# A change to a kernel

A Trainium2 kernel in raw Bass. Each change is traced through the code before it is run; then its result is given, and at the end why.

## The inputs

From the reference program:

~~~python
D_MODEL = 2048
BATCH = 1
SEQ = 256
DEPTH = 2
MEM_LEN = 256
MEM_HEADS = 4
MEM_HEAD_DIM = 128
MEM_WIDTH = MEM_HEADS * MEM_HEAD_DIM
MIX_WIDTH = D_MODEL - MEM_WIDTH
POOL_WINDOWS = (2, 4, 8, 16)
N_POOL_GROUPS = len(POOL_WINDOWS)
POOL_GROUP_DIM = MIX_WIDTH // N_POOL_GROUPS
DIFF_HEADS = 12
DIFF_QK_DIM = 64
DIFF_V_DIM = 2 * DIFF_QK_DIM
ROPE_DIM = DIFF_QK_DIM // 4
ROPE_THETA = 500000.0
Q_BLOCK = 128
D_FF = 5632
CONV_WIDTH = 3
LN_EPS = 1e-5
RMS_EPS = 1e-6
DEEPNORM_ALPHA = (2.0 * DEPTH) ** 0.25
DEEPNORM_BETA = (8.0 * DEPTH) ** -0.25
N_POOL_LAYERS = (DEPTH + 1) // 2
N_DIFF_LAYERS = DEPTH // 2
POOL_IN_WIDTH = MIX_WIDTH + MEM_WIDTH
DIFF_IN_WIDTH = 3 * MIX_WIDTH + MEM_WIDTH
kernel_name = 'hybrid_pool_diffattn_deepnorm'
~~~

The reference program's inputs, by name, type and shape:

~~~text
x: float32 [1, 256, 2048]
mem: float32 [1, 256, 2048]
positions: int32 [1, 256]
pool_w_in: float32 [1, 2048, 2048]
pool_w: float32 [1, 4, 384, 384]
pool_scale: float32 [1, 1536]
diff_w_in: float32 [1, 2048, 5120]
diff_lambda_q1: float32 [1, 64]
diff_lambda_k1: float32 [1, 64]
diff_lambda_q2: float32 [1, 64]
diff_lambda_k2: float32 [1, 64]
diff_subln_g: float32 [1, 128]
mem_w_kv: float32 [2, 2048, 1024]
w_out: float32 [2, 2048, 2048]
ln1_g: float32 [2, 2048]
ln1_b: float32 [2, 2048]
ffn_w_up: float32 [2, 2048, 11264]
ffn_conv_w: float32 [2, 3, 11264]
ffn_conv_b: float32 [2, 11264]
ffn_w_down: float32 [2, 5632, 2048]
ln2_g: float32 [2, 2048]
ln2_b: float32 [2, 2048]
~~~

## The kernel

This version passes the check below. Parts that the changes do not touch are left out, as marked.

~~~python
import math
from contextlib import ExitStack
import numpy as np
import concourse.bass as bass
from concourse import mybir
F32 = mybir.dt.float32
F32R = mybir.dt.float32r
I32 = mybir.dt.int32
ALU = mybir.AluOpType
ACT = mybir.ActivationFunctionType
AX = mybir.AxisListType
P = 128
DEPTH = 2
S = 256
# ... lines 15 to 32 left out
PIECE = 4
# ... lines 34 to 37 left out
FF_CHUNKS = D_FF // CHUNK
# ... lines 39 to 68 left out
POOL_ENDS = [[f(POOL_KT.index(kt) for kt in range(GROUP_T * g, GROUP_T * g + GROUP_T)) for f in (min, max)] for g in range(4)]
POOL_BANK = (3, 2, 7, 6, 5, 4)
QK_PAIRS = [(w, half) for w in DIFF_ORDER if w == 9 or w < 6 for half in range(2)]
QK_SLOT = [4 * DIFF_ORDER.index(w) + 5 + half for w, half in QK_PAIRS]
# ... lines 73 to 76 left out
SCORE_SLOT = [4 * DIFF_ORDER.index(3 + h // 4) + 7 + h % 4 for h in range(HEADS)]
# ... lines 78 to 91 left out
class Stream:
    def __init__(self, before, chunks, pieces, width=CHUNK, apart=0):
        self.chunks, self.pieces, self.width, self.apart = chunks, pieces, width, apart
        self.first = before.first + before.chunks * before.pieces if before else 0
        self.uses = [len(range(s, pieces, SLOTS)) for s in range(SLOTS)]
        self.loads = [before.loads[s] + before.chunks * before.uses[s] - (s < before.apart) if before else 0 for s in range(SLOTS)]
        self.half0 = (before.half0 + before.pieces) % HALVES if before else 0
        self.tail = pieces % SLOTS != 0 or (before is not None and before.pieces % SLOTS != 0)
    def granule(self, c, k, j):
        return c * (self.pieces * PIECE) + ((self.first + k) * PIECE + j)
# ... lines 102 to 104 left out
    def slot_split(self, c, k):
        back = 3 if self.tail and k < 3 else SLOTS
        return self.granule(c, k - back, PIECE)
    def split_at(self, k, j):
        return (self.half0 + k) % HALVES * PIECE + j
    def split_free(self, c, k, j):
        back = HALVES * PIECE
        if self.pieces % HALVES and k < HALVES and not (isinstance(c, int) and c == 0):
            back = PIECE if k == 0 else 3 * PIECE
        return self.granule(c, k, j) - back + 1
    def used(self, c):
        return self.granule(c, self.pieces, 0)
class Order:
    def __init__(self, eng, sem):
        self.eng, self.sem, self.count, self.steps = eng, sem, 0, 0
# ... lines 120 to 128 left out
def build(nc, a):
    ctx = ExitStack()
    def sb(name, shape, dt=F32, stack=ctx):
        return stack.enter_context(nc.sbuf_tensor(name, shape, dt))
    def sem(name):
        return ctx.enter_context(nc.semaphore(name))
    sb("split_margin", [P, SPLIT_MARGIN])
    raw = sb("raw", [P, SLOTS, PIECE * CHUNK])
# ... lines 137 to 142 left out
    def region(name, parts):
        stack = ExitStack()
        made = [sb(f"{name}_{n}", shape, dt, stack) for n, shape, dt in parts]
        stack.close()
        return made
# ... lines 148 to 161 left out
        ("kv", [P, 4, 512], F32), ("probs", [P, 2, TT, S], F32),
        ("scores", [P, TT, 2, S], F32), ("square", [P, 2 * TT, P], F32), ("rot", [P, 4, 128], F32)])
    held_split = [(f"w_{x}", [P, PIECE, CHUNK], F32R) for x in ("hi", "lo")]
    apart = ("apart", [P, APART], F32)
    pair_split = [(f"w_{x}", [P, 2, CHUNK], F32R) for x in ("hi", "lo")]
    _, _, _, _, up_hi2, up_lo2 = region("up_pair", [split_x, margin, ("act", [P, FF_T - 2 * PIECE - 5, 2, S], F32R), apart] + pair_split)
    _, _, _, _, _, _, _, kv_hi2, kv_lo2 = region("kv_head", [
        split_x, margin, ("kv", [P, 8, 512], F32), ("qmT", [P, MEM_HEADS, S], F32), ("moving_margin", [P, MOVING_MARGIN], F32),
        ("memT", [P, KT, 2, S], F32R), ("apart", [P, POOL_APART], F32)] + pair_split)
    head_split = [(f"w_{x}", [P, HEAD, CHUNK], F32R) for x in ("hi", "lo")]
    _, _, next_hi, next_lo, held_hi, held_lo, turned, rows = region("next", [split_x, margin] + head_split + [
        ("held_" + n, shape, dt) for n, shape, dt in held_split] + [("tokens", [P, TT, CHUNK], F32), ("rows", [P, 2, ROWS], F32)])
    _, _, _, next_raw = region("next_from", [split_x, margin, head_split[0], ("raw", [P, HEAD, CHUNK], F32)])
    out_gb, _, last_hi, last_lo = region("last", [("gb", [P, 2, D], F32), margin] + held_split)
    sb("regions", [P, (KT + FF_T) * 2 * S + STATIONARY_MARGIN])
    table = sb("table", [P, DEPTH, TABLE])
    ident = sb("ident", [P, P])
    mask = sb("mask", [P, 3, P])
    ident_r = sb("ident_r", [P, P], F32R)
    mask_r = sb("mask_r", [P, P], F32R)
    stats = sb("stats", [P, TT, 8, 6])
    mean_var = sb("mean_var", [P, TT, 2])
    rs1 = sb("rs1", [P, TT, 4])
    eps = sb("eps", [P, 2])
    rs_v = sb("rs_v", [P, TT, HEADS])
    rs_y = sb("rs_y", [P, TT, HEADS])
    rs_t = sb("rs_t", [P, TT, HEADS])
    rs_u = sb("rs_u", [P, TT, HEADS])
    mx = sb("mx", [P, 16])
    sums = sb("sums", [P, 16])
    recip = sb("recip", [P, HEADS, TT, 2])
    fold = sb("fold", [P, TT])
    lam_in = sb("lam_in", [P, 4, QK])
    lam = sb("lam", [P, 4])
    subln = sb("subln", [P, 1])
    steps16 = sb("steps16", [P, PAD], I32)
    pool_fix = sb("pool_fix", [P, len(WINDOWS), PAD])
    pos_i = sb("pos_i", [P, TT], I32)
    trig = sb("trig", [P, 7, TT, ROPE_HALF])
    acc = ctx.enter_context(nc.psum_tensor("acc", [P, 8, 512], F32))
    kv1_dram = nc.dram_tensor("kv1_dram", [P, 4, 512], F32, kind="Internal").ap()
    qmT = (qmT0, qmT1)
    normed_x = (xT, x_rows)
    probs = (probs0, probs1)
    kv = (kvbuf, kv1)
    def apart_at(st, c, k, j):
        return st in split_apart and isinstance(c, int) and (c, k, j // 2) == split_apart[st][2]
    def is_held(st, c, k):
# ... lines 210 to 215 stand in the diff
        return s_down0.granule(3, 4, 0) if st is s_diff else s_out[s_up.index(st)].used(0)
    def raw_place(st, c, k, j):
        if from_first(st, c):
            return first[:, PIECE * k + j, 0:CHUNK]
        if is_head(st, c, k):
            return next_raw[:, PIECE * k + j, :]
        return raw[:, k % SLOTS, j * CHUNK:j * CHUNK + st.width]
    def split_place(st, c, k, j):
        if is_head(st, c, k):
            return next_hi[:, PIECE * k + j, :], next_lo[:, PIECE * k + j, :]
        if is_held(st, c, k):
            hi, lo = (last_hi, last_lo) if st is s_down1 else (held_hi, held_lo)
            return hi[:, j, :], lo[:, j, :]
        if apart_at(st, c, k, j):
            hi, lo = split_apart[st][0:2]
            return hi[:, j % 2, :], lo[:, j % 2, :]
        at = st.split_at(k, j)
        return w_hi[:, at, 0:st.width], w_lo[:, at, 0:st.width]
    def bank(b, lo, hi):
        if isinstance(b, int):
            return acc[:, b, lo:hi]
        return acc[:, bass.ds(b, 1), lo:hi].rearrange("p a n -> p (a n)")
    def two(ap):
        return ap.rearrange("p (k s) -> p k s", k=2)
    def stage_place(b):
        return conv[:, b // 2 % 2, b % 2, :]
    s_kv = Stream(None, 4, 4, apart=SLOTS)
    s_pool_in = Stream(s_kv, 4, 4)
    s_pool_w = Stream(s_pool_in, 1, 3, MIX // 4)
    s_out0 = Stream(s_pool_w, 4, 4)
    s_up0 = Stream(s_out0, 2 * FF_CHUNKS, 4, apart=HEAD // PIECE)
    s_down0 = Stream(s_up0, 4, FF_T // PIECE)
    s_diff = Stream(s_down0, DIFF_W // CHUNK, 4, apart=HEAD // PIECE)
    s_out1 = Stream(s_diff, 4, 4)
    s_up1 = Stream(s_out1, 2 * FF_CHUNKS, 4, apart=HEAD // PIECE)
    s_down1 = Stream(s_up1, 4, FF_T // PIECE)
    split_apart = {s_kv: (kv_hi2, kv_lo2, (0, 0, 0)), s_pool_in: (pool_hi2, pool_lo2, (2, 2, 1)),
                   s_up0: (up_hi2, up_lo2, (1, 3, 1)), s_up1: (up_hi2, up_lo2, (1, 3, 1))}
    s_out, s_up, s_down = (s_out0, s_out1), (s_up0, s_up1), (s_down0, s_down1)
    normed_streams = (s_up0, s_diff, s_up1)
# ... lines 256 to 261 stand in the diff
    x_loaded, x_tok_loaded = [sem(f"x_loaded{i}") for i in range(4)], sem("x_tok_loaded")
    table_loaded, small_loaded = sem("table_loaded"), sem("small_loaded")
    zeroed, ident_made, steps_made, pads_made = sem("zeroed"), sem("ident_made"), sem("steps_made"), sem("pads_made")
    rounded, blank_made = sem("rounded"), sem("blank_made")
    pool_evacuated, pool_diffed, dT_hi, dT_made = sem("pool_evacuated"), sem("pool_diffed"), sem("dT_hi"), sem("dT_made")
    qm_evacuated = sem("qm_evacuated")
    kv_evacuated = sem("kv_evacuated")
    kv1_stored, kv1_loaded = sem("kv1_stored"), sem("kv1_loaded")
    dve_order = sem("dve_order")
    out_gb_loaded = sem("out_gb_loaded")
    stages = ["x", "mem", "ln1_0", "ln2_0", "ln1_1", "pool_mix", "diff_mix", "mem_o0", "mem_o1"]
    banked = {s: sem(f"{s}_banked") for s in stages}
    scaled = {s: sem(f"{s}_scaled") for s in stages}
    hi_split = {s: sem(f"{s}_hi_split") for s in stages}
    split = {s: sem(f"{s}_split") for s in stages}
    head_loaded = [sem(f"head_loaded{k}") for k in range(HEAD // PIECE)]
    rows_loaded, norm_made, rest_made = sem("rows_loaded"), sem("norm_made"), sem("rest_made")
    eps_made, var_made, root_made = sem("eps_made"), sem("var_made"), sem("root_made")
    up_copied, up_turned = sem("up_copied"), sem("up_turned")
    mem_scored = [sem(f"mem_scored{l}") for l in range(2)]
    mem_shifted = [sem(f"mem_shifted{l}") for l in range(2)]
    mem_exped = [sem(f"mem_exped{l}") for l in range(2)]
    mem_probs = [sem(f"mem_probs{l}") for l in range(2)]
    mem_pT = [sem(f"mem_pT{l}") for l in range(2)]
    mem_pT_copied = [sem(f"mem_pT_copied{l}") for l in range(2)]
    mem_o_made = [sem(f"mem_o_made{l}") for l in range(2)]
    mem_o_copied = [sem(f"mem_o_copied{l}") for l in range(2)]
    z_made = [[sem(f"z_made{l}{n}") for n in range(2)] for l in range(2)]
    tokens0_summed, tokens1_half = sem("tokens0_summed"), sem("tokens1_half")
    gb_loaded, gb_free = sem("gb_loaded"), sem("gb_free")
    tap_now = [[sem(f"tap_now{l}{s}") for s in range(2)] for l in range(2)]
    conv_made = [[sem(f"conv_made{l}{s}") for s in range(2)] for l in range(2)]
    silu_made = [sem(f"silu_made{l}") for l in range(2)]
    product_made = [sem(f"product_made{l}") for l in range(2)]
    act_hi = [sem(f"act_hi{l}") for l in range(2)]
    act_made = [sem(f"act_made{l}") for l in range(2)]
    h_evacuated = sem("h_evacuated")
    trig_arg, trig_made = sem("trig_arg"), sem("trig_made")
    lam_sum, lam_exp = sem("lam_sum"), sem("lam_exp")
    rotated, qk_banked, qk_copied = sem("rotated"), sem("qk_banked"), sem("qk_copied")
    scored, shifted, exped, mixed, masked = sem("scored"), sem("shifted"), sem("exped"), sem("mixed"), sem("masked")
    att_T, att_copied, o_made, squared = sem("att_T"), sem("att_copied"), sem("o_made"), sem("squared")
    o_normed = sem("o_normed")
    out_made, out_stored = sem("out_made"), sem("out_stored")
    scale_made, diag_made, out_centred, out_scaled, out_copied = (sem(x) for x in ("scale_made", "diag_made", "out_centred", "out_scaled", "out_copied"))
    block = ctx.enter_context(nc.Block())
    @block.sync
    def _(sp):
        def load_piece(st, c, k, w, col, piece=None):
            r = (k if piece is None else piece) * PIECE * P
            src = w[r:r + PIECE * P, bass.ds(col, st.width)].rearrange("(j p) n -> p j n", p=P)
            if is_head(st, c, k):
                sp.wait_ge(granule_used, head_free(st))
                sp.dma_start(next_raw[:, PIECE * k:PIECE * k + PIECE, :], src).then_inc(head_loaded[k], 16)
# ... lines 316 to 322 stand in the diff
            for k in range(st.pieces):
                load_piece(st, c, k, w, col, pieces[k] if pieces else None)
        def load_rows(l, n, n_ln, c):
            sp.wait_ge(gb_free, 2 * n_ln + 1 + c)
            for i, name in enumerate((f"ln{n + 1}_g", f"ln{n + 1}_b")):
                sp.dma_start(gb[:, i, :], a[name][l:l + 1, bass.ds(c * CHUNK + ROWS, CHUNK)].broadcast_to([P, CHUNK])).then_inc(gb_loaded, 16)
        def load_head_rows(l, n):
            sp.wait_ge(granule_used, s_down0.granule(3, 8, 0) if n == 1 else s_out[l].used(0))
            for i, name in enumerate((f"ln{n + 1}_g", f"ln{n + 1}_b")):
                sp.dma_start(rows[:, i, :], a[name][l:l + 1, 0:ROWS].broadcast_to([P, ROWS])).then_inc(rows_loaded, 16)
        for (lo, hi), loaded in zip(FIRST_PARTS, first_loaded):
            sp.dma_start(first[:, lo:hi, :], a["first"][:, lo:hi, :]).then_inc(loaded, 16)
        for k in range(4):
            load_piece(s_kv, 1, k, a["mem_w_kv"][0], CHUNK)
            sp.dma_start(x_raw[:, 4 * k:4 * k + 4, :], a["x_T"][:, 4 * k:4 * k + 4, :]).then_inc(x_loaded[k], 16)
        sp.dma_start(table[:, :, :], a["table"][:, :, :]).then_inc(table_loaded, 16)
        for i, name in enumerate(("diff_lambda_q1", "diff_lambda_q2", "diff_lambda_k1", "diff_lambda_k2")):
            sp.dma_start(lam_in[:, i, :], a[name][0:1, :].broadcast_to([P, QK])).then_inc(small_loaded, 16)
        sp.dma_start(subln[:, :], a["diff_subln_g"].rearrange("a p -> p a")).then_inc(small_loaded, 16)
        for t in range(TT):
            sp.dma_start(pos_i[:, t:t + 1], a["positions"][0:1, t * P:(t + 1) * P].rearrange("a p -> p a")).then_inc(small_loaded, 16)
        for c in range(2, 4):
            load_chunk(s_kv, c, a["mem_w_kv"][1], (c - 2) * CHUNK)
        sp.dma_start(x_tok[:, :, :], a["x"][0].rearrange("(t p) n -> p t n", p=P)).then_inc(x_tok_loaded, 16)
        for c in range(4):
            load_chunk(s_pool_in, c, a["pool_w_in"][0], POOL_ORDER[c] * CHUNK)
            if c == 1:
                sp.wait_ge(kv_evacuated, 4)
                sp.dma_start(kv1_dram[:, :, :], kvbuf[:, 4:8, :]).then_inc(kv1_stored, 16)
        load_chunk(s_pool_w, 0, a["pool_w"][0].rearrange("g r n -> (g r) n"), 0, POOL_W_PIECES)
        for l in range(DEPTH):
            if l == 1:
                for c in range(DIFF_W // CHUNK):
                    for k in range(4):
                        load_piece(s_diff, c, k, a["diff_w_in"][0], DIFF_ORDER[c] * CHUNK, OUT_PIECES[1][k] if c == DIFF_LAST else None)
                        if (c, k) == (0, 1):
                            load_head_rows(0, 1)
                        if k == 3 and 0 < c < 3:
                            load_rows(0, 1, 1, c - 1)
                    if c == 0:
                        sp.wait_ge(kv1_stored, 16)
                        sp.wait_ge(granule_used, s_down[0].used(3))
                        sp.dma_start(kv1[:, :, :], kv1_dram[:, :, :]).then_inc(kv1_loaded, 16)
            for c in range(4):
                load_chunk(s_out[l], c, a["w_out"][l], c * CHUNK, OUT_PIECES[1 if c == 3 else l])
            def load_pair(g):
                load_chunk(s_up[l], 2 * g, a["ffn_w_up"][l], g * CHUNK)
                load_chunk(s_up[l], 2 * g + 1, a["ffn_w_up"][l], g * CHUNK + D_FF)
            for k in range(4):
                load_piece(s_up[l], 0, k, a["ffn_w_up"][l], 0)
                if k == 1:
                    load_head_rows(l, 0)
            load_chunk(s_up[l], 1, a["ffn_w_up"][l], D_FF)
            load_rows(l, 0, 2 * l, 0)
            load_pair(1)
            load_rows(l, 0, 2 * l, 1)
            with nc.sync.Fori(2, FF_CHUNKS) as g:
                load_pair(g)
            load_chunk(s_down[l], 0, a["ffn_w_down"][l], 0)
            if l == 1:
                sp.wait_ge(granule_used, s_up[1].used(2 * FF_CHUNKS - 1))
                for i, name in enumerate(("ln2_g", "ln2_b")):
                    sp.dma_start(out_gb[:, i, :], a[name][1:2, :].broadcast_to([P, D])).then_inc(out_gb_loaded, 16)
            with nc.sync.Fori(1, 4) as c:
                load_chunk(s_down[l], c, a["ffn_w_down"][l], c * CHUNK)
        out_rows = a["out"][0].rearrange("(t p) n -> p t n", p=P)
        made = [0, 0]
        for t, cols, by in OUT_PARTS:
            made[by] += 1
            sp.wait_ge((out_made, out_copied)[by], made[by])
            sp.dma_start(out_rows[:, t, cols], x_tok[:, t, cols]).then_inc(out_stored, 16)
        sp.wait_ge(out_stored, 16 * (len(OUT_PARTS) + 1))
    @block.gpsimd
    def _(pool):
        nc.gpsimd.memset(ident[:, :], 0.0).then_inc(zeroed, 1)
        nc.gpsimd.memset(mask[:, :, :], 0.0).then_inc(zeroed, 1)
        pool.wait_ge(zeroed, 2)
        nc.gpsimd.affine_select(out=ident[:, :], in_=ident[:, :], compare_op=ALU.not_equal, fill=1.0,
                                base=0, pattern=[[-1, P]], channel_multiplier=1).then_inc(ident_made, 1)
        for t in (0, 2):
            ins = nc.gpsimd.affine_select(out=mask[:, t, :], in_=mask[:, t, :], compare_op=ALU.is_ge, fill=MASKED,
                                          base=0, pattern=[[-1, P]], channel_multiplier=1)
        ins.then_inc(ident_made, 1)
        nc.gpsimd.iota(steps16[:, :], pattern=[[1, PAD]], base=1, channel_multiplier=0).then_inc(steps_made, 1)
# ... lines 407 to 412 stand in the diff
            if j == 0 and is_head(st, c, k):
                act_e.wait_ge(head_loaded[k], 16 * (normed_streams.index(st) + 1))
            elif j == 0 and not from_first(st, c):
                act_e.wait_ge(piece_loaded[k % SLOTS], st.loaded(c, k))
            hi, _ = split_place(st, c, k, j)
            free = st.split_free(c, k, j)
            if st in normed_streams and isinstance(c, int) and c == 0:
                free = head_free(st) if is_head(st, c, k) else st.granule(0, 0, 0)
            if st in s_up and apart_at(st, c, k, j):
                free = s_out[s_up.index(st)].used(0)
            if is_held(st, c, k):
                free = st.used(0) if st in s_out else s_down0.granule(3, 6, 0) if st is s_down0 else s_up1.used(2 * FF_CHUNKS - 1)
            if not (isinstance(free, int) and free <= 0):
                act_e.wait_ge(granule_used, free)
            nc.scalar.activation(hi, raw_place(st, c, k, j), ACT.Copy).then_inc(hi_made, 1)
        def hi_piece(st, c, k):
            for j in range(PIECE):
                hi_granule(st, c, k, j)
        def split_hi(stage, b, dst, kt0, src, before=0):
            if src == "staged":
                act_e.wait_ge(scaled[stage], b + 1 - before)
                src = stage_place(b)
            else:
                act_e.wait_ge(banked[stage], b + 1)
            nc.scalar.activation(dst[:, kt0:kt0 + 2, 0, :], two(src), ACT.Copy).then_inc(hi_split[stage], 1)
        def root_table():
            act_e.wait_ge(eps_made, 1)
            nc.scalar.activation(eps[:, 1:2], eps[:, 0:1], ACT.Sqrt)
        def root(n_ln, t):
            act_e.wait_ge(var_made, 2 * n_ln + 1 + t)
            nc.scalar.activation(rs1[:, t, 3:4], mean_var[:, t, 1:2], ACT.Sqrt, bias=eps[:, 0:1]).then_inc(root_made, 1)
        def first_chunk(st, l, n):
            stage, n_ln, x = f"ln{n + 1}_{l}", 2 * l + n, normed_x[n]
            def hi_of(t, kt0, kts, b, made):
                act_e.wait_ge(banked[stage], made)
                nc.scalar.activation(x[:, kt0:kt0 + kts, 0, t * P:(t + 1) * P], acc[:, b, 0:kts * P].rearrange("p (k s) -> p k s", k=kts),
                                     ACT.Copy).then_inc(hi_split[stage], 1)
            def rest(t):
                act_e.wait_ge(norm_made, 2 * n_ln + 1 + t)
                nc.scalar.activation(x_tok[:, t, ROWS:D], x_tok[:, t, ROWS:D], ACT.Identity,
                                     bias=rs1[:, t, 2:3], scale=rs1[:, t, 1:2]).then_inc(rest_made, 1)
            def split_bank(b):
                act_e.wait_ge(banked[stage], b + 2)
                for f in range(2):
                    gain = LN_COL + 2 * n * KT + 2 * b + f
                    ins = nc.scalar.activation(stage_place(b)[:, f * S:(f + 1) * S], acc[:, b, f * S:(f + 1) * S], ACT.Identity,
                                               bias=table[:, l, gain + KT:gain + KT + 1], scale=table[:, l, gain:gain + 1])
                ins.then_inc(scaled[stage], 1)
                split_hi(stage, b, x, 2 * b, "staged", before=4)
# ... lines 462 to 512 left out
        def taps(l, s, g):
            act_e.wait_ge(granule_used, s_up[l].used(2 * g + s))
            if s == 1:
                act_e.wait_ge(lo_made, s_up[l].granule(2 * g + 1, 0, 0) + 1)
            elif not isinstance(g, int):
# ... lines 518 to 534 left out
        def kv_out(c):
            act_e.wait_ge(granule_used, s_kv.used(c))
# ... lines 537 to 546 left out
        for n in range(16):
            c, k = n // 4, n % 4
            for j in range(PIECE):
                i = PIECE * n + j
                if i == 0:
                    hi, raw_w = split_place(s_kv, 0, 0, 0)[0], raw_place(s_kv, 0, 0, 0)
                    act_e.wait_ge(first_loaded[0], 16)
                    nc.scalar.activation(hi[:, 0:HALF], raw_w[:, 0:HALF], ACT.Copy).then_inc(half_hi, 1)
                    nc.scalar.activation(hi[:, HALF:], raw_w[:, HALF:], ACT.Copy).then_inc(hi_made, 1)
                else:
                    if any(lo == i for lo, _ in FIRST_PARTS):
                        mem_hi([lo for lo, _ in FIRST_PARTS].index(i))
# ... lines 559 to 571 left out
        def pool_out(c):
            act_e.wait_ge(granule_used, s_pool_in.used(c))
# ... lines 574 to 582 left out
        for n in range(16):
            c, k = n // 4, n % 4
            for j in range(PIECE):
                hi_granule(s_pool_in, c, k, j)
                mem_beside(0, n, j, MEM_SLOT[0])
                if (k, j) == (0, 3):
                    if c == 0:
                        kv_out(3)
                    elif c == 1:
                        act_e.wait_ge(granule_used, s_pool_in.used(0))
# ... lines 593 to 611 left out
        for l in range(DEPTH):
# ... lines 613 to 619 left out
            else:
                def h_out(c):
                    act_e.wait_ge(granule_used, s_diff.used(c))
# ... lines 623 to 693 left out
            with nc.scalar.Fori(1, 3) as c:
# ... lines 695 to 707 left out
            def ffn_up(g):
                hi_piece(s_up[l], 2 * g + 1, 0)
                if isinstance(g, int):
                    act_e.wait_ge(granule_used, s_up[l].used(0))
# ... lines 712 to 715 left out
                silu(l, 0, g)
                silu(l, 1, g)
                hi_piece(s_up[l], 2 * g + 1, 3)
            first_chunk(s_up[l], l, 0)
            ffn_up(0)
            with nc.scalar.Fori(1, FF_CHUNKS) as g:
                ffn_gate(g)
                ffn_up(g)
            last = FF_CHUNKS - 1
            hi_piece(s_down[l], 0, 0)
            taps(l, 1, last)
            hi_piece(s_down[l], 0, 1)
            for b in range(2):
                for j in range(PIECE):
                    hi_granule(s_down[l], 0, 2 + b, j)
                    if j == 1:
                        act_hi_part(l, b, last)
            for k in range(4, FF_T // PIECE):
                hi_piece(s_down[l], 0, k)
            with nc.scalar.Fori(1, 3) as c:
                for k in range(FF_T // PIECE):
                    hi_piece(s_down[l], c, k)
            for k in range(FF_T // PIECE):
                hi_piece(s_down[l], 3, k)
        def diagonal(t):
            act_e.wait_ge(scale_made, 2 * (2 * DEPTH - 1) + 1 + t)
            nc.scalar.activation(conv[:, 0, t, 0:P], ident[:, :], ACT.Copy, scale=rs1[:, t, 1:2]).then_inc(diag_made, 1)
        def out_copy(n, t, cs):
            act_e.wait_ge(out_scaled, n + 1)
            nc.scalar.activation(x_tok[:, t, cs], acc[:, n, :], ACT.Copy).then_inc(out_copied, 1)
        root_table()
        root(2 * DEPTH - 1, 0)
        diagonal(0)
        root(2 * DEPTH - 1, 1)
        out_copy(0, 0, QUARTER[3])
        diagonal(1)
        for q in range(2):
            out_copy(1 + q, 1, QUARTER[1 + q])
        act_e.wait_ge(out_copied, 3)
        nc.scalar.dma_start(a["out"][0, P:2 * P, QUARTER[2]], x_tok[:, 1, QUARTER[2]]).then_inc(out_stored, 16)
    @block.vector
    def _(dve):
        order = Order(dve, dve_order)
        def loop(start, end, per, body):
            before, steps = order.count, order.steps
            with nc.vector.Fori(start, end) as i:
                order.count = before + (i - start) * per
                body(i)
# ... lines 764 to 772 stand in the diff
        def scale_bank(stage, b, src, gain, bias=None, filled=None):
            if filled is not None:
                dve.wait_ge(granule_used, filled)
            else:
                dve.wait_ge(banked[stage], b + 1)
            if b >= 4:
                dve.wait_ge(split[stage], b - 3)
            for f in range(2):
                args = (bias(f), ALU.mult, ALU.add) if bias else (1.0, ALU.mult, ALU.mult)
                ins = nc.vector.tensor_scalar(stage_place(b)[:, f * S:(f + 1) * S], src[:, f * S:(f + 1) * S], gain(f), *args)
            ins.then_inc(scaled[stage], 1)
        def split_lo(stage, b, dst, kt0, src, after=0):
            dve.wait_ge(hi_split[stage], b + 1 + after)
            nc.vector.tensor_tensor(dst[:, kt0:kt0 + 2, 1, :], two(src), dst[:, kt0:kt0 + 2, 0, :].bitcast(F32),
                                    ALU.subtract).then_inc(split[stage], 1)
        def rsqrt(of):
            v, y, t, u = of(rs_v), of(rs_y), of(rs_t), of(rs_u)
            order.done(nc.vector.tensor_scalar(y.bitcast(I32), v.bitcast(I32), -0.5, RSQRT_MAGIC, ALU.mult, ALU.add))
            order.done(nc.vector.tensor_tensor(t, y, y, ALU.mult))
            order.done(nc.vector.scalar_tensor_tensor(t, t, -RSQRT_STEP, v, ALU.mult, ALU.mult))
            order.done(nc.vector.scalar_tensor_tensor(y, t, RSQRT_STEP * RSQRT_CENTRE, y, ALU.add, ALU.mult))
            order.done(nc.vector.tensor_tensor(t, y, y, ALU.mult))
            order.done(nc.vector.tensor_tensor(t, t, v, ALU.mult))
            order.done(nc.vector.tensor_scalar(u, t, 0.375, -1.25, ALU.mult, ALU.add))
            order.done(nc.vector.tensor_tensor(u, u, t, ALU.mult))
            order.done(nc.vector.scalar_tensor_tensor(y, u, 1.875, y, ALU.add, ALU.mult))
        def resid_out(st, c):
            dve.wait_ge(granule_used, st.used(c))
            for t in range(TT):
                cols = x_tok[:, t, bass.ds(c * CHUNK, CHUNK)]
                order.then(nc.vector.scalar_tensor_tensor(cols, cols, ALPHA, bank(2 * c + t, 0, CHUNK), ALU.mult, ALU.add))
            order.wait()
            def row(t, at):
                return stats[:, t, bass.ds(at, 1), :].rearrange("p a n -> p (a n)")
            order.then(nc.vector.bn_stats(row(0, c), x_tok[:, 0, bass.ds(c * CHUNK, CHUNK)]))
            for half in range(2):
                order.then(nc.vector.bn_stats(row(1, c * 2 + half), x_tok[:, 1, bass.ds(c * CHUNK + half * HALF, HALF)]))
        def proj_chunk(st, c):
            lo_piece(st, c, 0)
            resid_out(st, c - 1)
            for k in range(1, st.pieces):
                lo_piece(st, c, k)
        def last_proj_chunk(st):
            lo_piece(st, 3, 0)
            for j in range(PIECE - 1):
                lo_granule(st, 3, 1, j)
            resid_out(st, 2)
            lo_granule(st, 3, 1, PIECE - 1)
            for k in range(2, st.pieces):
# ... lines 822 to 828 left out
        def resid_tokens1(st, half, n_ln):
            if half == 0:
                dve.wait_ge(tokens1_half, n_ln + 1)
            else:
                dve.wait_ge(granule_used, st.used(3))
# ... lines 834 to 854 left out
        def norm_chunk(l, n, st, nxt):
            stage, n_ln, x = f"ln{n + 1}_{l}", 2 * l + n, normed_x[n]
            def centred_rows(t, lo, hi):
                cols = x_tok[:, t, lo:hi]
                order.then(nc.vector.scalar_tensor_tensor(cols, cols, mean_var[:, t, 0:1], rows[:, 0, lo:hi], ALU.subtract, ALU.mult))
# ... lines 860 to 868 left out
            def lo_of(t, kt0, kts, b, made):
                dve.wait_ge(hi_split[stage], made)
                ts = slice(t * P, (t + 1) * P)
                nc.vector.tensor_tensor(x[:, kt0:kt0 + kts, 1, ts], acc[:, b, 0:kts * P].rearrange("p (k s) -> p k s", k=kts),
                                        x[:, kt0:kt0 + kts, 0, ts].bitcast(F32), ALU.subtract).then_inc(split[stage], 1)
# ... lines 874 to 933 left out
        def mem_o_lo(l, b):
            dve.wait_ge(hi_split[f"mem_o{l}"], b + 1)
            kts = slice(MIX_T + 2 * b, MIX_T + 2 * b + 2)
            nc.vector.tensor_tensor(x_rows[:, kts, 1, :], qmT[l][:, 2 * b:2 * b + 2, :], x_rows[:, kts, 0, :].bitcast(F32),
                                    ALU.subtract).then_inc(split[f"mem_o{l}"], 1)
# ... lines 939 to 955 left out
        def act_lo_part(l, b, g):
            dve.wait_ge(act_hi[l], g * 2 + (b + 1))
            kts = bass.ds(g * 4 + 2 * b, 2)
            nc.vector.tensor_tensor(act[:, kts, 1, :], two(conv[:, 1, b, :]), act[:, kts, 0, :].bitcast(F32),
                                    ALU.subtract).then_inc(act_made[l], 1)
# ... lines 961 to 979 left out
        def reduce_angles(turns):
# ... lines 981 to 984 left out
            order.done(nc.vector.tensor_scalar(turn, turn, whole, None, ALU.subtract))
# ... lines 986 to 999 left out
        def mem_lo(part):
# ... lines 1001 to 1005 left out
            nc.vector.tensor_tensor(memT[:, lo:hi, 1, :], first[:, lo:hi, CHUNK:CHUNK + S], memT[:, lo:hi, 0, :].bitcast(F32),
                                    ALU.subtract).then_inc(split["mem"], 1)
        def x_lo(b):
            dve.wait_ge(hi_split["x"], b + 1)
            kts = slice(2 * b, 2 * b + 2)
            nc.vector.tensor_tensor(xT[:, kts, 1, :], x_raw[:, kts, :], xT[:, kts, 0, :].bitcast(F32), ALU.subtract).then_inc(split["x"], 1)
        for n in range(16):
            c, k = n // 4, n % 4
            for j in range(PIECE):
# ... lines 1015 to 1017 left out
                if any(lo == i for lo, _ in FIRST_PARTS):
                    mem_lo([lo for lo, _ in FIRST_PARTS].index(i))
# ... lines 1020 to 1035 left out
        def lambda_value():
            dve.wait_ge(lam_exp, 1)
            order.done(nc.vector.tensor_tensor(lam[:, 0:1], lam[:, 3:4], lam[:, 2:3], ALU.subtract))
            order.done(nc.vector.tensor_scalar(lam[:, 0:1], lam[:, 0:1], -LAM_INIT, None, ALU.add))
            order.then(nc.vector.tensor_scalar(subln[:, :], subln[:, :], 1.0 - LAM_INIT, None, ALU.mult))
        def pool_step(f, n, g, i):
# ... lines 1042 to 1052 left out
            if i == doublings + 1:
                ins = nc.vector.scalar_tensor_tensor(pool_h[:, fs, PAD:PAD + S], src[:, fs, PAD:PAD + S], 1.0 / WINDOWS[g],
                                                     pool_h[:, fs, PAD:PAD + S], ALU.mult, ALU.subtract)
# ... lines 1056 to 1072 left out
        def dT_lo_part(c):
# ... lines 1074 to 1076 left out
            nc.vector.tensor_tensor(dT[:, kt:kt + 4, 1, :], pool_h[:, :, PAD:PAD + S],
                                    dT[:, kt:kt + 4, 0, :].bitcast(F32), ALU.subtract).then_inc(dT_made, 1)
# ... lines 1079 to 1109 left out
        for l in range(DEPTH):
            if l == 0:
                def pool_scale(i):
                    kt = MIX_T - 2 - 2 * i
                    scale_bank("pool_mix", i, acc[:, POOL_BANK[kt // 2], :], lambda f: table[:, 0, SCALE_COL + kt + f:SCALE_COL + kt + f + 1],
                               filled=s_pool_w.granule(0, 0, 1) + max(POOL_ENDS[(kt + f) // GROUP_T][1] for f in range(2)))
# ... lines 1116 to 1126 left out
            else:
                def rotate(c):
# ... lines 1129 to 1144 left out
                    order.then(nc.vector.tensor_tensor(x1, tmp[0], tmp[1], ALU.subtract))
# ... lines 1146 to 1177 left out
                def beside(n, j):
# ... lines 1179 to 1197 left out
                    if (n, j) in NORM_AT:
                        norm_heads(4 * NORM_AT.index((n, j)))
                norm_chunk(0, 1, s_down[0], s_diff)
# ... lines 1201 to 1249 left out
            lo_piece(s_down[l], 0, 0)
            conv_bank(l, 1, 0, last)
            lo_piece(s_down[l], 0, 1)
            conv_bank(l, 1, 1, last)
            product(l, 0, last)
            lo_piece(s_down[l], 0, 2)
            product(l, 1, last)
            act_lo_part(l, 0, last)
            lo_piece(s_down[l], 0, 3)
            act_lo_part(l, 1, last)
            for k in range(4, FF_T // PIECE):
                lo_piece(s_down[l], 0, k)
            dve.wait_ge(gb_free, 4 * l + 2 + 1)
            loop(1, 3, 5, lambda c: proj_chunk(s_down[l], c))
            last_proj_chunk(s_down[l])
        def centred(t, cs):
            cols = x_tok[:, t, cs]
            nc.vector.scalar_tensor_tensor(cols, cols, mean_var[:, t, 0:1], out_gb[:, 0, cs], ALU.subtract, ALU.mult).then_inc(out_centred, 1)
        def scaled_out(t, cs, centred_parts):
            cols = x_tok[:, t, cs]
            dve.wait_ge(out_centred, centred_parts)
            nc.vector.scalar_tensor_tensor(cols, cols, rs1[:, t, 1:2], out_gb[:, 1, cs], ALU.mult, ALU.add).then_inc(out_made, 1)
        last_ln = 2 * DEPTH - 1
        resid_tokens0(last_ln)
        dve.wait_ge(out_gb_loaded, 32)
        norm_rsqrt(last_ln, 0)
        centred(0, slice(0, 2 * CHUNK))
        centred(0, slice(2 * CHUNK, D))
        scaled_out(0, slice(0, 2 * CHUNK), 1)
        scaled_out(0, QUARTER[2], 2)
        resid_tokens1(s_down[1], 0, last_ln)
        resid_tokens1(s_down[1], 1, last_ln)
        norm_rsqrt(last_ln, 1, beside=lambda: centred(1, QUARTER[0]))
        centred(1, QUARTER[1])
        scaled_out(1, QUARTER[0], 3)
        for q in (2, 3):
            centred(1, QUARTER[q])
        scaled_out(1, QUARTER[3], 6)
    @block.tensor
    def _(pe):
        def product3(out, w, x, start, stop):
            pe.matmul(out, w[0], x[0], start=start, stop=False, skip_group_check=True)
            pe.matmul(out, w[0], x[1], start=False, stop=False, skip_group_check=True)
            return pe.matmul(out, w[1], x[0], start=False, stop=stop, skip_group_check=True)
        def features_granule(st, c, k, j, src, bank0):
            kt = PIECE * k + j
            hi, lo = split_place(st, c, k, j)
            pe.wait_ge(lo_made, st.granule(c, k, j) + 1)
            for f in range(4):
                fs = slice(f * P, (f + 1) * P)
                ins = product3(bank(bank0 + f // 2, (f % 2) * S, (f % 2 + 1) * S), (hi[:, fs], lo[:, fs]),
                               (src[:, kt, 0, :], src[:, kt, 1, :]), kt == 0 and f % 2 == 0, kt == KT - 1)
            ins.then_inc(granule_used, 1)
# ... lines 1303 to 1309 stand in the diff
                               (hi, lo), (k, j) == (0, 0), (k, j) == (st.pieces - 1, PIECE - 1))
            ins.then_inc(granule_used, 1)
        def features_chunk(st, c, src, bank0):
            for k in range(st.pieces):
                for j in range(PIECE):
                    features_granule(st, c, k, j, src, bank0)
        def tokens_chunk(st, c, src, bank0, pieces=None, ready=None):
            for k in range(st.pieces):
                for j in range(PIECE):
                    if ready is not None and j % 2 == 0:
                        pe.wait_ge(ready, 2 * k + j // 2 + 1)
                    tokens_granule(st, c, k, j, src, bank0, pieces[k] if pieces else None)
        def last_tokens_chunk(st, src, pieces=None, ready=None, norm=None):
            c, first = 3, st.pieces - HELD
            def last_product(t, k, j, cols=slice(0, CHUNK), to=None, first=(0, 0)):
                kt, ts = PIECE * (pieces[k] if pieces else k) + j, slice(t * P, (t + 1) * P)
                hi, lo = split_place(st, c, k, j)
                out = acc[:, LAST_BANK[t] if to is None else to, 0:cols.stop - cols.start]
                return product3(out, (src[:, kt, 0, ts], src[:, kt, 1, ts]), (hi[:, cols], lo[:, cols]),
                                (k, j) == first, (k, j) == (st.pieces - 1, PIECE - 1))
            for k in range(first):
                for j in range(PIECE):
                    if ready is not None and j % 2 == 0:
                        pe.wait_ge(ready, 2 * k + j // 2 + 1)
                    pe.wait_ge(lo_made, st.granule(c, k, j) + 1)
                    last_product(0, k, j)
                    last_product(1, k, j).then_inc(granule_used, 1)
            granules = [(k, j) for k in range(first, st.pieces) for j in range(PIECE)]
            for k, j in granules:
                pe.wait_ge(lo_made, st.granule(c, k, j) + 1)
                ins = last_product(0, k, j)
            ins.then_inc(tokens0_summed, 1)
            def first_quad(q):
                l, n = norm
                pe.wait_ge(z_made[l][n], 1 + q)
                transpose_kts(0, QUAD_BANK[0][q], PIECE * q, PIECE).then_inc(banked[f"ln{n + 1}_{l}"], 1)
            for i, (k, j) in enumerate(granules[:-3]):
                last_product(1, k, j).then_inc(granule_used, 1)
            if norm:
                first_quad(0)
                first_quad(1)
            for k, j in granules[-3:]:
                ins = last_product(1, k, j, slice(0, HALF))
            ins.then_inc(tokens1_half, 1)
            for k, j in granules[-3:]:
                last_product(1, k, j, slice(HALF, CHUNK), LAST_BANK[2], granules[-3]).then_inc(granule_used, 1)
        def transpose_kts(t, b, kt0, kts):
            for f in range(kts):
# ... lines 1358 to 1364 left out
        def normed_chunk(st, l, n):
            stage, z, x = f"ln{n + 1}_{l}", z_made[l][n], normed_x[n]
            def product(i, t):
                hi, lo = split_place(st, 0, i // PIECE, i % PIECE)
                ts = slice(t * P, (t + 1) * P)
                pe.wait_ge(lo_made, st.granule(0, 0, i) + 1)
                return product3(acc[:, t, :], (x[:, i, 0, ts], x[:, i, 1, ts]), (hi, lo), i == 0, i == KT - 1)
            def transposed(t, b, kt0, kts, made):
                pe.wait_ge(z, made)
# ... lines 1374 to 1381 left out
            for i in range(HEAD):
# ... lines 1383 to 1390 left out
                product(i, 1).then_inc(granule_used, 1)
            for i in range(HEAD, KT):
# ... lines 1393 to 1398 left out
                product(i, 1).then_inc(granule_used, 1)
# ... lines 1400 to 1436 left out
        def early_granule(i):
            hi, lo = split_place(s_kv, 0, i // PIECE, i % PIECE)
# ... lines 1439 to 1441 left out
            if i == 0:
                pe.wait_ge(head_rounded, 1)
                pe.wait_ge(half_hi, 1)
                for f in range(4):
                    if f == 2:
                        pe.wait_ge(hi_made, 1)
# ... lines 1448 to 1451 left out
            else:
                pe.wait_ge(split["mem"], i + 1)
                pe.wait_ge(hi_made, i + 1)
# ... lines 1455 to 1457 left out
            pe.wait_ge(lo_made, i + 1)
            for f in range(4):
                ins = product(f, lo, 0)
            ins.then_inc(granule_used, 1)
# ... lines 1462 to 1464 left out
        for n in range(16):
# ... lines 1466 to 1468 left out
            for j in range(PIECE):
                i = PIECE * n + j
                if i >= SINGLES and any(lo == i for lo, _ in FIRST_PARTS):
                    pe.wait_ge(split["mem"], [lo for lo, _ in FIRST_PARTS].index(i) + 1)
# ... lines 1473 to 1493 left out
        for k in range(3):
# ... lines 1495 to 1497 left out
            for j in range(PIECE):
                kt = PIECE * POOL_W_PIECES[k] + j
                g = kt // GROUP_T
                hi, lo = split_place(s_pool_w, 0, k, j)
                pe.wait_ge(lo_made, s_pool_w.granule(0, k, j) + 1)
# ... lines 1503 to 1510 left out
                ins.then_inc(granule_used, 1)
        for l in range(DEPTH):
# ... lines 1513 to 1521 left out
            else:
# ... lines 1523 to 1537 left out
                def beside(n, j):
                    mem_beside(1, n, j, MEM_SLOT[1])
                    for h in range(HEADS):
                        if (n, j) == (SCORE_SLOT[h], 0):
                            pe.wait_ge(qk_copied, QK_PAIRS.index((3 + h // 4, h % 4 // 2)) + 1)
# ... lines 1543 to 1576 left out
                    for h in range(HEADS):
# ... lines 1578 to 1584 left out
                        if (n, j) == VALUE_AT[h]:
                            if h % 4 == 0:
                                pe.wait_ge(h_evacuated, DIFF_ORDER.index(6 + h // 4) + 1)
                            if h == 0:
                                pe.wait_ge(qk_copied, QK_PAIRS.index((1, 1)) + 1)
# ... lines 1590 to 1620 left out
            with nc.tensor.Fori(1, 3) as c:
# ... lines 1622 to 1635 left out
            with nc.tensor.Fori(1, FF_CHUNKS) as g:
# ... lines 1637 to 1640 left out
            with nc.tensor.Fori(0, 3) as c:
                tokens_chunk(s_down[l], c, act, c * 2, ready=act_made[l])
            last_tokens_chunk(s_down[l], act, norm=(0, 1) if l == 0 else None)
# ... lines 1644 to 1671 left out
    laid_out.update(x_T=x_T, first=np.concatenate([first_keys, mem_T], axis=2))
# ... lines 1673 to 1680 left out
~~~

## The check

Each version is built for the chip and then run in the instruction-level simulator with its race detector on. The run must end, and the outputs must be finite and agree with the reference within bounds. A version can fail by a data race, a semaphore race, a deadlock, NaN or inf, wrong values, a read of memory that it has not written, or a refusal by the build. The simulator fills memory that was never written with NaN and refuses most reads of bytes that still belong to an earlier tile. The race detector takes semaphore waits and drains, with what follows from them, as order. Queue order serves between TensorE's matmuls and transposes, except in the row-tile case below; on another engine it does not order a compute instruction's write after an earlier compute instruction's read, whatever the distance. It also counts as data races, when nothing orders them, two engines on one PSUM bank and 32-partition quadrant, reads included; two matmuls from different row tiles of one tiling mode into one bank and quadrant; and two Pool instructions in which different Q7 cores both read or both write the same 16 partitions, the cores being counted from each operand's start partition. A wait on an engine's compute instruction covers its earlier compute instructions. Most reads of SBUF or PSUM bytes last written under another tensor's name are refused, padding included.

## Change 1, to the kernel above

~~~diff
--- before.py
+++ after.py
@@ -210,6 +210,10 @@
         return st in s_out + s_down and isinstance(c, int) and (c, k) == (3, st.pieces - 1)
     def from_first(st, c):
         return st is s_kv and c == 0
+    def by_pool(st, c, j):
+        return st in s_down and j == PIECE - 1 and not (isinstance(c, int) and c == 3)
+    def pool_lo_count(st, c, k):
+        return c * st.pieces + (s_down.index(st) * 3 * st.pieces + k + 1)
     def is_head(st, c, k):
         return st in normed_streams and isinstance(c, int) and c == 0 and k < HEAD // PIECE
     def head_free(st):
@@ -256,6 +260,7 @@
     piece_loaded = [sem(f"piece_loaded{s}") for s in range(SLOTS)]
     hi_made = sem("hi_made")
     lo_made = sem("lo_made")
+    pool_lo_made = sem("pool_lo_made")
     granule_used = sem("granule_used")
     first_loaded = [sem(f"first_loaded{i}") for i in range(len(FIRST_PARTS))]
     head_rounded, half_hi = sem("head_rounded"), sem("half_hi")
@@ -316,7 +321,7 @@
                 return
             free = st.slot_split(c, k)
             if not (isinstance(free, int) and free <= 0) and not (st is s_kv and c == 1):
-                sp.wait_ge(lo_made, free)
+                sp.wait_ge(granule_used if st in s_down else lo_made, free)
             dst = raw[:, k % SLOTS, :].rearrange("p (j n) -> p j n", n=CHUNK)[:, :, 0:st.width]
             sp.dma_start(dst, src).then_inc(piece_loaded[k % SLOTS], 16)
         def load_chunk(st, c, w, col, pieces=None):
@@ -407,6 +412,12 @@
         nc.gpsimd.memset(gb[:, :, :], 0.0).then_inc(gb_free, 1)
         pool.wait_ge(granule_used, s_kv.used(3))
         nc.gpsimd.memset(pool_h[:, :, 0:PAD], 0.0).then_inc(pads_made, 1)
+        for st in s_down:
+            with nc.gpsimd.Fori(0, 3) as c:
+                for k in range(st.pieces):
+                    pool.wait_ge(hi_made, st.granule(c, k, PIECE - 1) + 1)
+                    hi, lo = split_place(st, c, k, PIECE - 1)
+                    nc.gpsimd.tensor_tensor(lo, raw_place(st, c, k, PIECE - 1), hi.bitcast(F32), ALU.subtract).then_inc(pool_lo_made, 1)
     @block.scalar
     def _(act_e):
         def hi_granule(st, c, k, j):
@@ -764,9 +775,12 @@
                 assert order.steps - steps == per, (order.steps - steps, per)
             order.count = before + (end - start) * per
         def lo_granule(st, c, k, j):
+            if by_pool(st, c, j):
+                return
             dve.wait_ge(hi_made, st.granule(c, k, j) + 1)
             hi, lo = split_place(st, c, k, j)
-            nc.vector.tensor_tensor(lo, raw_place(st, c, k, j), hi.bitcast(F32), ALU.subtract).then_inc(lo_made, 1)
+            made = 2 if j == PIECE - 2 and by_pool(st, c, PIECE - 1) else 1
+            nc.vector.tensor_tensor(lo, raw_place(st, c, k, j), hi.bitcast(F32), ALU.subtract).then_inc(lo_made, made)
         def lo_piece(st, c, k):
             for j in range(PIECE):
                 lo_granule(st, c, k, j)
@@ -1303,7 +1317,10 @@
         def tokens_granule(st, c, k, j, src, bank0, piece=None):
             kt = PIECE * (k if piece is None else piece) + j
             hi, lo = split_place(st, c, k, j)
-            pe.wait_ge(lo_made, st.granule(c, k, j) + 1)
+            if by_pool(st, c, j):
+                pe.wait_ge(pool_lo_made, pool_lo_count(st, c, k))
+            else:
+                pe.wait_ge(lo_made, st.granule(c, k, j) + 1)
             for t in range(TT):
                 ts = slice(t * P, (t + 1) * P)
                 ins = product3(bank(bank0 + t, 0, CHUNK), (src[:, kt, 0, ts], src[:, kt, 1, ts]),
~~~

### Trace

1. The diff, hunk by hunk.
- `by_pool` and `pool_lo_count` are added: the last granule (j = 3) of each `s_down` piece, except where c is the Python 3.
- One semaphore, `pool_lo_made`, is added.
- `load_piece` waits on `granule_used` instead of `lo_made` for `s_down`.
- Pool gains two `Fori(0, 3)` loops of `tensor_tensor` from `raw` and `w_hi` into `w_lo`.
- `lo_granule` skips those granules and raises `lo_made` by 2 at j = 2.
- `tokens_granule` waits on `pool_lo_made` for them.

2. Coverage of c. Do the engines agree on who writes each low part? DVE runs c = 0 as an integer, `loop(1, 3, 5, ...)`, then `last_proj_chunk` with the integer 3. `by_pool` is true for c = 0 and for the loop register, false for 3. Pool runs 0, 1, 2. PE runs `Fori(0, 3)` through `tokens_chunk`, then `last_tokens_chunk`, which waits on `lo_made` for c = 3. All 33 granules per layer have one writer, and c = 3 stays wholly with DVE. Ownership is consistent.

3. Counts on `pool_lo_made`. D_FF = 5632 gives FF_T = 44 and 11 pieces. Layer 0: c = 0, k = 0 waits for 1; c = 1, k = 5 waits for 11 + 6 = 17; c = 2, k = 10 waits for 22 + 11 = 33. Layer 1: the offset is 1 * 3 * 11 = 33, so its first wait is 34 and its last is 66. Pool increments once per (st, c, k) in that order, so each value names the right instruction.

4. Counts on `lo_made`. Let G be the granule number of (c, k, 0). DVE leaves it at G + 1, G + 2, then G + 4 after j = 2. PE waits for G + 1, G + 2, G + 3 at j = 0..2; the third is met only by the increment of 2. Piece k + 1 starts at G + 5, as before. At c = 3, `by_pool(st, 3, 3)` is false, so `made` is 1 and four increments remain. Later streams see the old numbering.

5. Does anything take `lo_made` = G + 4 as proof that granule 3 was split? The old raw-slot wait did; it now reads `granule_used`. PE increments that for j = 3 only after `pe.wait_ge(pool_lo_made, ...)`, so the load into a raw slot follows Pool's read. With 11 pieces the slot arithmetic fits SLOTS = 4: (c, 0) goes back 3 to piece 8, (c, 1) to piece 9, (c, 2) to piece 10. (c, 3) goes back 4 to piece 10, later than its slot's last user, piece 7. A middle case, (1, 6), waits for piece 2 used. The suspicion closes.

6. The loads after `s_down0` belong to `s_diff` and still use `lo_made`. The last tenants of the raw slots are pieces of c = 3, split by DVE. Pool's last reads, in c = 2, lie before the c = 3 loads, which waited on `granule_used` on the same SP. The head pieces go to `next_raw` under `head_free`. Order holds there.

7. Pool's write of `w_lo`. Could PE still read the previous contents? Pool waits for `hi_made >= granule + 1`. The matching activation first waited on `granule_used` with `split_free`, for the same split slot. At (1, 0, 3) this goes back PIECE, to (0, 10, 3), and adds 1: PE has finished that granule. At k = 1 it goes back three pieces to piece 9, which fits two halves and 11 pieces. PE to ACT to Pool is a semaphore chain. DVE's later c = 3 writes into Pool's old places have the same chain, as does ACT's rewrite of `w_hi` after Pool's read.

8. Pool beside Pool. Every operand starts at partition 0 on 128 partitions, so each Q7 core keeps its own 16. Different instructions read what ACT and DMA wrote, never what Pool wrote immediately before. The Trainium skill's GPSIMD page warns only about a core reading another core's preceding output; that case does not arise here.

9. Deadlock from the later raw wait. For the first down chunk, (0, 2) and (0, 3) wait until the last up chunk is used; all its loads are already issued. (0, 4) waits for down piece 0 to be used. PE needs `act_made` 1 and 2 there, which come from g = 0, so the last product is not needed until piece 10. DVE splits pieces 0 to 3 among the conv and product steps without needing piece 4. ACT's hi granules for pieces 2 and 3 wait on their pieces' loads and on uses of earlier splits. No cycle appears.

10. Deadlock in c = 3. `tokens0_summed` needs the low parts of all held pieces before their `granule_used` increments. `is_held` and `s_down0.granule(3, 8, 0)` fit three held pieces, 8 to 10. Load (3, 10) waits for piece 6 used and (3, 8) for piece 4, both before the held group. At chunk borders, DVE does `lo_piece(c, 0)` before `resid_out(c - 1)`; load (c, 0) waits only for piece 8 of c - 1, whose splits by DVE are already behind it in DVE order. Pool never waits on DVE directly in these loops. Progress continues.

11. Pool startup and loop scope. The new loops follow `pool.wait_ge(granule_used, s_kv.used(3))` and the pad memset, with no printed Pool work after them to delay. Pool then waits for `hi_made` values of `s_down0`, and layer 1 follows. `hi_made` is raised by ACT alone, each wait is a monotone threshold, and `pool_lo_made` has one producer. No semaphore race follows.

12. Operand legality and names. `raw`, `w_hi` and `w_lo` are SBUF, so the no-PSUM rule is respected. With a register c, `split_place` returns `w_hi`, `w_lo`: the head, held and apart tests all need an integer or another stream. ACT writes hi and DMA writes raw under those names before Pool reads. The output stays F32R with F32 inputs, the same arithmetic as DVE. The Trainium skill's overview gives compute semaphores an increment of 1, while `then_inc(lo_made, 2)` uses 2; whether a builder refuses that is not stated. Whether Pool accepts an F32R output is also not stated.

13. Weighing. No ordering hole or wrong count was found. The riskiest new access is Pool's read of raw granule 3 against the next DMA into that slot, closed by `sp.wait_ge(granule_used if st in s_down else lo_made, free)` together with PE's wait on `pool_lo_made`. The remaining doubt is a build refusal of the increment of 2 or of the F32R output on Pool. The forecast is a pass.

Verdict before the run: it passes the check (chance of passing: 82 in 100).

### Result

The version passed the check. It also gave the right result on a Trainium2 chip.

## Why change 1 passed

A near version failed with a data race:

~~~text
RaceCondition: Single-core race (core 0)
WRITE(raw) without proper synchronization with prior op READ(raw) which is Activation instruction #767, but this WRITE is only synchronized with Activation instructions through #766. The current op is SDMA packets on HWDGE queue of SP (qSPDynamicHW) engines 0,1,2,3,4,5,6,7,8,9,10,11,12,13,14,15 (#170 on engine 0).
Prior Instruction I-1935 : ACT Activation wait:S[granule_used]>=552 out=[dt.float32r@w_hi_set+3584:[[4096, 128], [1, 512]]] in=[dt.float32@raw_set+1536:[[8192, 128], [1, 512]], 0, 1, 0] func=ActivationFunctionType.Copy  update:S[hi_made]++1
[cut]
~~~

From that version to this one:

~~~diff
--- before.py
+++ after.py
@@ -322,5 +322,5 @@
             free = st.slot_split(c, k)
             if not (isinstance(free, int) and free <= 0) and not (st is s_kv and c == 1):
-                sp.wait_ge(granule_used if st in s_down and not isinstance(c, int) else lo_made, free)
+                sp.wait_ge(granule_used if st in s_down else lo_made, free)
             dst = raw[:, k % SLOTS, :].rearrange("p (j n) -> p j n", n=CHUNK)[:, :, 0:st.width]
             sp.dma_start(dst, src).then_inc(piece_loaded[k % SLOTS], 16)
~~~

The easiest place to break is raw-slot reuse. For a Pool-owned piece, DVE skips j = 3 and raises `lo_made` by 2 at j = 2, after waiting only for `hi_made` up to j = 2. So `lo_made` reaches the piece's end while ACT and Pool may still read granule 3.

The line `sp.wait_ge(granule_used if st in s_down else lo_made, free)` prevents this. PE raises `granule_used` for j = 3 only after `pool_lo_made`; Pool raised that after `hi_made`, so both readers are covered.

The near version kept `lo_made` when c was an integer, which includes the first down chunk. The streams before it total 64 + 64 + 12 + 64 + 352 = 556 granules, so (0, 0, 3) is granule 559. The message's `granule_used>=552` is 559 - 8 + 1, taking HALVES as 2, and `raw_set+1536` is 3 * 512, slot 0, j = 3. The pair is therefore likely ACT's read of (0, 0, 3) and the load of (0, 4), whose wait was `lo_made` at 560. DVE could give 560 having seen ACT only through j = 2: "only synchronized with Activation instructions through #766", while the read is #767.

The deciding rule comes from the code and the message: a wait orders only what preceded the increments it needs.

The trace in hindsight. The forecast was right. Step 5 decided it: it asked who takes `lo_made` = G + 4 as proof for granule 3, and followed `granule_used` back through `pool_lo_made`. Its recounts hold: 33 and 66 on `pool_lo_made`, piece 2 for (1, 6), pieces 8, 9 and 10 for the first three loads. Step 10 rests on HELD, whose value is left out; the printed `is_held` itself names only the last piece. Steps 5 and 7 likewise take SLOTS and HALVES from left-out lines, though the message's row length 8192 fits four slots. The result settles both doubts of step 12: the increment of 2 and the F32R output on Pool were accepted, and the chip result was right.

To carry over. When part of an engine's work moves to another engine and the old counter is bumped to keep its totals, check every wait on that counter, in each integer and loop-register case, for reads it no longer covers. Follow any replacement semaphore back to every reader of the reused buffer.
